# A change to a kernel

A Trainium2 kernel in Tile. Each change is traced through the code before it is run; then its result is given, and at the end why.

## The inputs

From the reference program:

~~~python
D_MODEL = 2048
BATCH = 1
SEQ = 512
DEPTH = 1
N_META = 16
CONV_K = 4
GDN_HEADS = 8
GDN_DK = 128
GDN_DV = 128
GDN_CHUNK = 64
GLA_HEADS = 4
GLA_DK = 128
GLA_DV = 256
GLA_CHUNK = 16
GLA_GATE_RANK = 16
GLA_GATE_NORMALIZER = 16.0
GDN_QK = GDN_HEADS * GDN_DK
GDN_V = GDN_HEADS * GDN_DV
GLA_QK = GLA_HEADS * GLA_DK
GLA_V = GLA_HEADS * GLA_DV
MIX_WIDTH = GDN_V + GLA_V
D_FF = -(-8 * D_MODEL // (3 * 256)) * 256
IN_SPLITS = (2 * GDN_QK + GDN_V, GDN_V, GDN_HEADS, GDN_HEADS, GLA_QK, GLA_QK, GLA_V, GLA_V, GLA_GATE_RANK)
D_IN = sum(IN_SPLITS)
IN_OFFSETS = tuple(int(i) for i in np.cumsum(IN_SPLITS)[:-1])
NORM_EPS = 1e-6
kernel_name = "hybrid_gdn_gla_meta_block"
_first_inputs = setup_inputs
_narrow_inputs = setup_inputs
~~~

The reference program's inputs, by name, type and shape:

~~~text
x: float32 [1, 512, 2048]
meta_tokens: float32 [16, 2048]
attn_norm_w: float32 [1, 2048]
w_in: float32 [1, 2048, 7200]
gdn_conv_w: float32 [1, 4, 3072]
gdn_a_log: float32 [1, 8]
gdn_dt_bias: float32 [1, 8]
gdn_norm_w: float32 [1, 128]
gla_gate_w2: float32 [1, 16, 512]
gla_gate_b: float32 [1, 512]
gla_norm_w: float32 [1, 256]
w_out: float32 [1, 2048, 2048]
ffn_norm_w: float32 [1, 2048]
w_gate: float32 [1, 2048, 5632]
w_up: float32 [1, 2048, 5632]
w_down: float32 [1, 5632, 2048]
final_norm_w: float32 [2048]
~~~

## The kernel

This version passes the check below. Parts that the changes do not touch are left out, as marked.

~~~python
import math
from contextlib import ExitStack
import concourse.bass as bass
import concourse.tile as tile
from concourse import mybir
from concourse.masks import make_identity
from concourse._compat import with_exitstack
F32 = mybir.dt.float32
F32R = mybir.dt.float32r
I32 = mybir.dt.int32
AF = mybir.ActivationFunctionType
ALU = mybir.AluOpType
AX = mybir.AxisListType.X
PSUM = bass.MemoryType.PSUM
DRAM = bass.MemoryType.DRAM
P = 128
D = 2048
KT = D // P
NM = 16
T = 512
NT = T // P
L = NM + T
HL = L // 2
DFF = 5632
EPS = 1e-6
GH, DK = 8, 128
LH = 4
O_Q, O_K, O_V, O_Z, O_A = 0, 1024, 2048, 3072, 4096
O_LQ, O_LK, O_LV, O_LR, O_LO = 4112, 4624, 5136, 6160, 7184
NCH = 5
AR = 21
TB = 11
RAW = 2
WB = 3
DMA_NS = (500, 3500)
SEM_NS = 140
WARM = 9
ORDER = "q0 k0 a0 v0 q1 k1 v1 q2 k2 v2 q3 k3 v3 Q0 V0 V1 Q1 V2 V3 z0 z1 z2 z3 R0 R1 R2 R3"
ZC = 1
EAGER = 1
LATE = 3
SPARE = 2
LIM = 6500
SP_CONV = 2
SP_GLA = 2
SQ = 1
SG = 1
INV = 2
PTB = 8
UB = 3
N2S = 22
KBLK = (12, 12, 10, 6, 4)
CS = [NM] + [P] * 4
CO = [0] + [NM + P * i for i in range(4)]
# ... lines 55 to 57 left out
    dma = 0.0
    chain = 0.0
class Paced:
    def __init__(self, eng, clock, fixed, rate):
        self.eng, self.clock, self.fixed, self.rate = eng, clock, fixed, rate
        self.end = 0.0
# ... lines 64 to 86 left out
):
    nc = tc.nc
    clock = Clock()
    V, A, G, PE, SP = (Paced(*a) for a in (
# ... lines 91 to 93 left out
    LN_EXP = "natural_log_exp_and_others"
    def pool(stack, name, **kw):
        return stack.enter_context(tc.tile_pool(name=name, bufs=kw.pop("bufs", 1), **kw))
    const = pool(ctx, "const")
    wp = pool(ctx, "wp")
# ... lines 99 to 106 left out
    def pd(name):
        return psD.tile([P, 512], F32, name=name, tag="d")
    def pm(name):
        return psM.tile([P, 512], F32, name=name, tag="m")
    live, promised = [0], [0]
    def ta(name, w=L):
        live[0] += 1
        return ar.tile([P, 536], F32, name=name, tag="a")[:, 0:w]
    def tb(name, dt=F32):
        return mx.tile([P, 2, P], dt, name=name, tag="b", bufs=TB)
    def two(ap):
        return ap.rearrange("p (h c) -> p h c", h=2)
    def flat(ap):
        return ap.rearrange("p a b -> p (a b)")
    tasks = []
    lim = [LIM]
    def tick():
        for t in list(tasks):
            if max(V.end, A.end) > clock.now + lim[0]:
                break
            if t[1] <= clock.now:
                step(t)
        clock.chain = clock.now
    def step(t):
        clock.chain = clock.now
        clock.dma = 0.0
        t[1] = math.inf
        try:
            t[1] = (next(t[0]) or 0) + max(clock.chain, clock.dma)
        except StopIteration:
            tasks.remove(t)
    def spawn(gen):
        tasks.append([gen, 0])
    def drain():
        while tasks:
            clock.now += 500
            tick()
    def need(ok):
        stop = clock.now + 1e6
        while not ok():
            assert clock.now < stop
            clock.now += 200
            tick()
    hooks = []
    flags = set()
    def until(f):
        while f not in flags:
            yield
    def free(n):
        live[0] -= n
    def room(n, spare):
        while live[0] + n > AR - spare:
            yield
    def room_now(n):
        promised[0] -= n
        need(lambda: live[0] + n <= AR)
    held = {}
    def acquire(tag, n=1):
        while held.get(tag, 0) >= n:
            yield
        held[tag] = held.get(tag, 0) + 1
    def release(tag):
        held[tag] -= 1
    granules = []
    state = {"dma": 0, "split": 0}
    def grow(i):
        while len(granules) <= i and jobs:
            next_job()
    def fetch(i, eng=A):
        grow(i)
        while state["dma"] <= min(i, len(granules) - 1):
            g = granules[state["dma"]]
            pl, tag, n = g.get("place", (None, "raw", RAW))
            g["raw"] = (pl or wp).tile([P, g["kk"], g["cols"]], F32, name="raw", tag=tag, bufs=n)
            for ap, c in g["loads"]:
                eng.dma_start(out=g["raw"][:, :, c:c + ap.shape[-1]], in_=ap)
            state["dma"] += 1
    def split(i):
        grow(i)
        while state["split"] <= min(i, len(granules) - 1):
            fetch(state["split"])
            g = granules[state["split"]]
            state["split"] += 1
            raw = g.pop("raw")
            if "split" in g:
                g["w"] = g["split"](raw)
                continue
            last_split()
            h = wp.tile([P, g["kk"], g["cols"]], F32R, name="wh", tag="wh", bufs=WB)
            l = wp.tile([P, g["kk"], g["cols"]], F32R, name="wl", tag="wl", bufs=WB)
            A.copy(out=h, in_=raw)
            V.tensor_tensor(out=l, in0=raw, in1=h.bitcast(F32), op=ALU.subtract)
            g["w"] = (h, l)
    def run_granules(a, b):
        for i in range(a, b):
            g = granules[i]
            split(i + WB - 2)
            fetch(i + WB + RAW - 2)
            for n, u in enumerate(g["units"]):
                u(*g["w"])
                clock.chain = clock.now
                if n == (5 if hooks else 0):
                    split(i + WB - 1)
                if hooks:
                    hooks.pop(0)()
                else:
                    tick()
            split(i + WB - 1)
            g.pop("w", None)
            if g["after"]:
                g["after"]()
    A.preload_act_table_set(LN_EXP)
    ident = const.tile([P, P], F32, name="ident")
    make_identity(nc, ident)
    onesR = const.tile([P, P], F32R, name="onesR")
    ones = onesR.bitcast(F32)
    one_c = const.tile([P, 1], F32, name="one_c")
    V.memset(one_c, 1.0)
    V.tensor_copy(out=onesR, in_=one_c.to_broadcast([P, P]))
    eps_c = const.tile([P, 1], F32, name="eps_c")
    V.memset(eps_c, EPS)
    eps_q = const.tile([P, 1], F32, name="eps_q")
    V.memset(eps_q, EPS * DK)
    colA = const.tile([P, P], F32, name="colA")
    colB = const.tile([P, 8], F32, name="colB")
    rowsA, rowsB = flat(tb("rowsA"))[:, 0:P], tb("rowsB")
    rowsB = flat(rowsB)[:, 0:P]
    mt = [mx.tile([P, 4, 2, P], F32, name="nt", tag="nt", bufs=2).rearrange("p a b c -> p (a b c)") for _ in range(2)]
    A.dma_start(out=rowsA[96:112], in_=attn_w.rearrange("o (r c) -> (o r) c", c=P))
    A.dma_start(out=rowsA[112:128], in_=ffn_w.rearrange("o (r c) -> (o r) c", c=P))
    A.dma_start(out=rowsA[0:96], in_=conv_w.rearrange("o i (t c) -> (o i t) c", c=P))
    for g in range(2):
        A.dma_start(out=mt[g][0:NM], in_=meta[:, 1024 * g:1024 * g + 1024])
    aw = colA[:, 96:112]
    fw = colA[:, 112:128]
    gdnw = colB[:, 0:1]
    tri = mx.tile([P, P], F32, name="tri")
    suR = mx.tile([P, P], F32R, name="suR")
    su = suR.bitcast(F32)
    hi64 = mx.tile([P, 1], F32, name="hi64")
    rowm = mx.tile([P, NCH], F32, name="rowm")
    bd32 = mx.tile([P, P], F32, name="bd32")
    lm = {s: mx.tile([P, 64], F32, name=f"lm{s}") for s in (1, 2, 4, 8, 16, 32, 64)}
    alog_b = mx.tile([P, GH], F32, name="alog_b")
    dtb_b = mx.tile([P, GH], F32, name="dtb_b")
    z64 = mx.tile([P, 2, P], F32, name="z64")
    z128 = mx.tile([P, 2, P], F32, name="z128")
    idd = dram.tile([33, 32], F32, name="idd", tag="idd", bufs=1)
    ntms = [mx.tile([32, 2, 32], F32, name=f"ntm{i}") for i in range(2)]
    def t_consts():
        G.affine_select(out=tri, in_=ones, pattern=[[1, P]], compare_op=ALU.is_ge, fill=0.0, base=0,
                        channel_multiplier=-1)
        G.tensor_tensor(out=suR, in0=ones, in1=tri, op=ALU.subtract)
        V.memset(hi64, 0.0)
        V.memset(hi64[64:128], 1.0)
# ... lines 262 to 267 left out
        def blocks(dst, step, w):
            n, m = dst.shape[1:]
            G.affine_select(out=dst, in_=ones[:, 0:n * m].rearrange("p (n m) -> p n m", m=m),
                            pattern=[[-step, n], [0, m]], compare_op=ALU.is_ge, fill=0.0, base=0, channel_multiplier=1)
            G.affine_select(out=dst, in_=dst, pattern=[[step, n], [0, m]], compare_op=ALU.is_ge, fill=0.0,
                            base=w - 1, channel_multiplier=-1)
        blocks(bd32.rearrange("p (n m) -> p n m", m=32), 32, 32)
        yield
        for s in (1, 2, 4, 8, 16, 32, 64):
            blocks(lm[s].rearrange("p (n s) -> p n s", s=s), 2 * s, s)
            yield
        V.memset(rowsB, 0.0)
        SP.dma_start(out=rowsB[0:1], in_=gdn_w)
        SP.dma_start(out=rowsB[1:3], in_=gla_w.rearrange("o (r c) -> (o r) c", c=P))
        SP.dma_start(out=rowsB[3:7], in_=gate_b.rearrange("o (r c) -> (o r) c", c=P))
        SP.dma_start(out=alog_b, in_=a_log[0].partition_broadcast(P))
        SP.dma_start(out=dtb_b, in_=dt_bias[0].partition_broadcast(P))
        SP.dma_start(out=idd[0:32, :], in_=ident[0:32, 0:32])
        SP.dma_start(out=idd[32:33, :], in_=ident[64:65, 0:32])
        yield
        cps = pm("cps")
        PE.transpose(out=cps[:, 0:P], in_=rowsB, identity=ident)
        V.tensor_copy(out=colB, in_=cps[:, 0:8])
        flags.add("consts")
    def rstd_of(dst, ssq, n):
        A.activation(out=dst, in_=ssq, func=AF.Ln, bias=eps_c[0:ssq.shape[0]], scale=1.0 / n)
        A.activation(out=dst, in_=dst, func=AF.Exp, scale=-0.5)
    def row_bcast(*jobs):
        for _, cols, dg in jobs:
            n, t = cols.shape
            V.tensor_tensor(out=dg[0:n, 0:t * n].rearrange("p (t n) -> p t n", n=n),
                            in0=ident[0:n, None, 0:n].to_broadcast([n, t, n]),
                            in1=cols.unsqueeze(2).to_broadcast([n, t, n]), op=ALU.mult)
        yield
        for dst, cols, dg in jobs:
            n, t = cols.shape
            ps = pm("rb")
            mm(out=ps[:, 0:t * n], lhsT=ones[0:n, :], rhs=dg[0:n, 0:t * n], start=True, stop=True)
            V.tensor_copy(out=dst, in_=ps[:, 0:t * n])
    nA = [npA.tile([P, 8, L], F32R, name=f"nA{i}") for i in range(2)]
    nB = [npB.tile([P, 8, L], F32R, name=f"nB{i}") for i in range(2)]
    def nk(k):
        return [(nA if k < 8 else nB)[i][:, k % 8, :] for i in range(2)]
    R1 = const.tile([P, L], F32, name="R1")
    xv = x.rearrange("b (t p) d -> p (b t) d", p=P)
    ssq = const.tile([P, NT, 4], F32, name="ssq")
    ssm4 = const.tile([NM, 4], F32, name="ssm4")
    ssm = const.tile([NM, 1], F32, name="ssm")
    rs4 = const.tile([P, NT], F32, name="rs4")
    xq = [[ta(f"x{g}_{t}", 512) for t in range(NT)] for g in range(4)]
    def load_x(g):
        for t in range(NT):
            SP.dma_start(out=xq[g][t], in_=xv[:, t, 512 * g:512 * g + 512])
    def n_meta():
        mps = pm("mps")
        for k in range(KT):
            PE.transpose(out=mps[:, NM * k:NM * k + NM], in_=mt[k // 8][0:NM, P * (k % 8):P * (k % 8) + P],
                         identity=ident[0:NM, 0:NM])
        mtmp = flat(tb("mtmp")).rearrange("p (k c) -> p k c", c=NM)
        V.tensor_tensor(out=mtmp, in0=mps[:, 0:256].rearrange("p (k c) -> p k c", c=NM),
                        in1=aw.unsqueeze(2).to_broadcast([P, KT, NM]), op=ALU.mult)
        for i, n in enumerate((nA, nB)):
            A.copy(out=n[0][:, :, 0:NM], in_=mtmp[:, 8 * i:8 * i + 8, :])
            V.tensor_tensor(out=n[1][:, :, 0:NM], in0=mtmp[:, 8 * i:8 * i + 8, :],
                            in1=n[0][:, :, 0:NM].bitcast(F32), op=ALU.subtract)
    n_done = [0]
    def n_tile(k):
        ps = pm("xT")
        for t in range(NT):
            PE.transpose(out=ps[:, P * t:P * t + P], in_=xq[k // 4][t][:, P * (k % 4):P * (k % 4) + P],
                         identity=ident)
        h, l = nk(k)
        A.activation(out=h[:, NM:L], in_=ps, func=AF.Copy, scale=aw[:, k:k + 1])
        V.scalar_tensor_tensor(out=l[:, NM:L], in0=ps, scalar=aw[:, k:k + 1], in1=h[:, NM:L].bitcast(F32),
                               op0=ALU.mult, op1=ALU.subtract)
        n_done[0] = k + 1
    def junk():
        return mx.tile([P, L], F32, name="sg1", tag="sg1", bufs=SG)[:, 0:512]
    def x_sq(g, t):
        A.activation(out=junk(), in_=xq[g][t], func=AF.Square, accum_out=ssq[:, t, g:g + 1])
    def m_sq(g):
        A.activation(out=junk()[0:NM], in_=mt[g // 2][0:NM, 512 * (g % 2):512 * (g % 2) + 512], func=AF.Square,
                     accum_out=ssm4[:, g:g + 1])
    def t_norm():
        V.tensor_reduce(out=rs4, in_=ssq, axis=AX, op=ALU.add)
        V.tensor_reduce(out=ssm, in_=ssm4, axis=AX, op=ALU.add)
        rstd_of(rs4, rs4, D)
        rstd_of(ssm, ssm, D)
        yield
        yield from row_bcast((R1[:, 0:NM], ssm, mx.tile([P, L], F32, name="dg", tag="sg1", bufs=SG)),
                             (R1[:, NM:L], rs4, mx.tile([P, L], F32, name="dg", tag="sq", bufs=SQ)))
        flags.add("R1")
    w_in_v = w_in[0].rearrange("(k p) c -> p k c", p=P)
    def job(loads, evac, full=True, cols=256, mw=P, kk=4, after=None, mid=None, begin=None, hv=None):
        nct = max(1, cols // P)
        hv = hv or ([(0, HL), (HL, L)] if full else [(NM, L)])
        bank = {}
        def unit(ct, k, i):
            def f(wh, wl):
                if k == 0:
                    if ct == 0 and begin:
                        begin()
                    bank[ct] = [pd("dn") for _ in hv]
                w_h, w_l = (w[:, i, mw * ct:mw * ct + mw] for w in (wh, wl))
                need(lambda: k < n_done[0])
                n_h, n_l = nk(k)
                for lhs, mov, pi in ((w_h, n_h, 0), (w_h, n_l, 1), (w_l, n_h, 2)):
                    for hi, (a, b) in enumerate(hv):
                        mm(out=bank[ct][hi][0:mw, 0:b - a], lhsT=lhs, rhs=mov[:, a:b],
                           start=(k == 0 and pi == 0), stop=(k == KT - 1 and pi == 2))
                if k == KT - 1:
                    need(lambda: "R1" in flags)
                    for hi, (a, b) in enumerate(hv):
                        evac(ct, bank[ct][hi][0:mw, 0:b - a], a, b)
            return f
        for g in range(KT // kk):
            granules.append(dict(
                loads=[(w_in_v[:, kk * g:kk * g + kk, c0:c0 + w], c) for c0, w, c in loads], kk=kk, cols=cols,
                units=[unit(ct, kk * g + i, i) for ct in range(nct) for i in range(kk)],
                after=after if g == KT // kk - 1 else mid if g == KT // kk // 2 - 1 else None))
    def r1_evac(dst):
        def ev(ct, ps, a, b):
            V.tensor_tensor(out=dst[ct][:, a:b], in0=ps, in1=R1[0:ps.shape[0], a:b], op=ALU.mult)
        return ev
    tokc = mx.tile([P, NCH, 32], F32, name="tokc")
    gT = mx.tile([P, NCH, GH], F32, name="gT")
    gTH = mx.tile([P, NCH, GH], F32R, name="gTH")
    gTL = mx.tile([P, NCH, GH], F32R, name="gTL")
    bT = mx.tile([P, NCH, GH], F32, name="bT")
    t1 = mx.tile([P, NCH, GH], F32, name="t1")
    t2 = mx.tile([P, NCH, GH], F32, name="t2")
    nea = mx.tile([P, GH], F32, name="nea")
    exg = mx.tile([P, 3, NCH, GH], F32, name="exg")
    neg_egc = mx.tile([P, NCH, GH], F32, name="neg_egc")
    abT = mx.tile([64, L], F32, name="abT")
    def ab_job():
        hv = [(0, HL), (HL, L)]
        bank = []
        def split_ab(raw):
            w = wp.tile([P, 8, 64], F32R, name="wab", tag="wh", bufs=WB)
            A.copy(out=w[:, :, 0:32], in_=raw)
            V.tensor_tensor(out=w[:, :, 32:64], in0=raw, in1=w[:, :, 0:32].bitcast(F32), op=ALU.subtract)
            return (w,)
        def unit(k):
            def f(w):
                if k == 0:
                    bank.extend(pd("dn") for _ in hv)
                n_h, n_l = nk(k)
                for rows, mov, first in ((32, n_l, False), (64, n_h, False)) if k else ((64, n_h, True), (32, n_l, False)):
                    for ps, (a, b) in zip(bank, hv):
                        mm(out=ps[0:rows, 0:HL], lhsT=w[:, k % 8, 0:rows], rhs=mov[:, a:b], start=first,
                           stop=(k == KT - 1 and rows == 64))
                if k == KT - 1:
                    for ps, (a, b) in zip(bank, hv):
                        V.tensor_tensor(out=abT[:, a:b], in0=ps[0:64, 0:HL], in1=R1[0:64, a:b], op=ALU.mult)
                    spawn(t_ab())
            return f
        for g in range(2):
            granules.append(dict(
                loads=[(w_in_v[:, 8 * g:8 * g + 8, c0:c0 + 16], c) for c0, c in ((O_LO, 0), (O_A, 16))],
                kk=8, cols=32, split=split_ab, units=[unit(8 * g + i) for i in range(8)], after=None))
    def t_ab():
        yield from until("consts")
        V.memset(tokc, 0.0)
        ps = pm("abt")
# ... lines 433 to 436 left out
        V.tensor_copy(out=tokc[0:NM, 0, :], in_=halves[0:NM, 0, 0:32])
        V.tensor_copy(out=tokc[:, 1:NCH, :], in_=halves[:, 1:NCH, 0:32])
        V.tensor_tensor(out=tokc[0:NM, 0, :], in0=tokc[0:NM, 0, :], in1=halves[0:NM, 0, 32:64], op=ALU.add)
        V.tensor_tensor(out=tokc[:, 1:NCH, :], in0=tokc[:, 1:NCH, :], in1=halves[:, 1:NCH, 32:64], op=ALU.add)
        bc = lambda ap: ap[:, None, :].to_broadcast([P, NCH, GH])
        V.tensor_tensor(out=t1, in0=tokc[:, :, 16:24], in1=bc(dtb_b), op=ALU.add)
        yield
        A.activation(out=t2, in_=t1, func=AF.Abs)
        A.activation(out=t2, in_=t2, func=AF.Exp, scale=-1.0)
        A.activation(out=t2, in_=t2, func=AF.Ln, bias=one_c)
        A.activation(out=nea, in_=alog_b, func=AF.Exp)
        A.activation(out=bT, in_=tokc[:, :, 24:32], func=AF.Exp, scale=-1.0)
        yield
        V.scalar_tensor_tensor(out=t1, in0=t1, scalar=0.0, in1=t2, op0=ALU.max, op1=ALU.add)
        V.scalar_tensor_tensor(out=t1, in0=t1, scalar=-1.0, in1=bc(nea), op0=ALU.mult, op1=ALU.mult)
        V.tensor_tensor(out=gT, in0=t1, in1=rowm.unsqueeze(2).to_broadcast([P, NCH, GH]), op=ALU.mult)
        V.tensor_scalar(out=bT, in0=bT, scalar1=1.0, scalar2=None, op0=ALU.add)
        V.reciprocal(out=bT, in_=bT)
        V.tensor_copy(out=gTH, in_=gT)
        V.tensor_tensor(out=gTL, in0=gT, in1=gTH.bitcast(F32), op=ALU.subtract)
        yield
        ps = pm("gc")
        for i, m in enumerate((tri, su, ones)):
            mm(out=ps[:, 40 * i:40 * i + 40], lhsT=m, rhs=flat(gT), start=True, stop=True)
        A.activation(out=exg.rearrange("p i c h -> p (i c h)"), in_=ps[:, 0:120], func=AF.Exp)
        V.tensor_scalar(out=neg_egc, in0=exg[:, 0], scalar1=-1.0, scalar2=None, op0=ALU.mult)
        flags.add("ab")
    OM = [None] * 16
    mixd = dram.tile([KT, P, T], F32, name="mixd", tag="mixd", bufs=1)
    def t_silu(t, w):
        yield from acquire("sg1", SG)
        sg = mx.tile([P, L], F32, name="sg1", tag="sg1", bufs=SG)[:, 0:w]
        A.activation(out=sg, in_=t, func=AF.Abs)
        yield
        A.activation(out=sg, in_=sg, func=AF.Exp, scale=-1.0)
        A.activation(out=sg, in_=sg, func=AF.Ln, bias=one_c)
        yield
        V.scalar_tensor_tensor(out=sg, in0=t, scalar=0.0, in1=sg, op0=ALU.min, op1=ALU.subtract)
        yield
        A.activation(out=sg, in_=sg, func=AF.Exp)
        yield
        V.tensor_tensor(out=t, in0=t, in1=sg, op=ALU.mult)
        release("sg1")
    def squares(t, w):
        sH = mx.tile([P, L], F32R, name="sqH", tag="sqH", bufs=SQ)[:, 0:w]
        sL = mx.tile([P, L], F32R, name="sqL", tag="sqL", bufs=SQ)[:, 0:w]
        sq = mx.tile([P, L], F32, name="sq", tag="sq", bufs=SQ)[:, 0:w]
        A.activation(out=sq, in_=t, func=AF.Square)
        A.copy(out=sH, in_=sq)
        yield
        V.tensor_tensor(out=sL, in0=sq, in1=sH.bitcast(F32), op=ALU.subtract)
        return sq, (sH, sL)
    pres = {}
    def gdn_job(j, gi):
        def begin():
            room_now(2)
            pres[j, gi] = [ta("pre", L + 3) for _ in range(2)]
            for p_ in pres[j, gi]:
                G.memset(p_[:, 0:3], 0.0)
        def ev(ct, ps, a, b):
            V.tensor_tensor(out=pres[j, gi][ct][:, 3 + a:3 + b], in0=ps, in1=R1[:, a:b], op=ALU.mult)
        hv = ((NM - 4, 270), (270, L)) if gi == 0 else None
        job([((O_Q, O_K, O_V)[gi] + 256 * j, 256, 0)], ev, begin=begin, hv=hv,
            after=lambda: flags.add(("pre", j, gi)))
    def t_conv(j, gi, h, res):
        t = 8 * gi + 2 * j + h
        yield from until(("pre", j, gi))
        pre = pres[j, gi][h]
        yield from room(1, SP_CONV)
        o = NM if gi == 0 else 0
        w = L - o
        res[h] = ta("acc")
        acc = res[h][:, o:L]
        A.activation(out=acc, in_=pre[:, o:L], func=AF.Copy, scale=colA[:, t:t + 1])
        yield
        for i in range(1, 4):
            V.scalar_tensor_tensor(out=acc, in0=pre[:, o + i:L + i], scalar=colA[:, 24 * i + t:24 * i + t + 1],
                                   in1=acc, op0=ALU.mult, op1=ALU.add)
            yield
        free(1)
        yield from t_silu(acc, w)
        if gi < 2:
            yield from acquire("sq", SQ)
            rs, pair = yield from squares(acc, w)
            yield
            hv = ((0, w),) if gi == 0 else ((0, HL), (HL, L))
            ps = [pm("l2")[:, 0:b - a] for a, b in hv]
            for i, t_ in enumerate(pair):
                for p_, (a, b) in zip(ps, hv):
                    mm(out=p_, lhsT=onesR, rhs=t_[:, a:b], start=(i == 0), stop=(i == 1))
            for p_, (a, b) in zip(ps, hv):
                if gi == 0:
                    A.activation(out=rs[:, a:b], in_=p_, func=AF.Ln, bias=eps_q, scale=float(DK))
                else:
                    A.activation(out=rs[:, a:b], in_=p_, func=AF.Ln, bias=eps_c)
            yield
            A.activation(out=rs, in_=rs, func=AF.Exp, scale=-0.5)
            yield
            V.tensor_tensor(out=acc, in0=acc, in1=rs, op=ALU.mult)
            release("sq")
        flags.add(("conv", j, gi, h))
    def blk(ap, odd):
        return ap.rearrange("p h (a b c) -> p h a b c", a=2, b=2)[:, :, :, odd, :]
    def t_pair(j):
# ... lines 541 to 545 left out
        for gi in range(2):
            for h in range(2):
                yield from until(("conv", j, gi, h))
        flags.add(("qk", j))
        yield from until("ab")
        dn = dram.tile([34, 32, 32], F32, name="dn", tag="dn")
        dy = dram.tile([34, 33, 32], F32, name="dy", tag="dy")
        yield from acquire("nt", 2)
        nt = mx.tile([P, 4, 2, P], F32, name="nt", tag="nt", bufs=2)
        ntm = ntms[j % 2]
        PTs = []
        def decays(c):
            n = CS[c]
            g2 = []
            for gx in (gTH, gTL):
                t = tb("g2", F32R)
                G.tensor_tensor(out=t[0:n, :, 0:n], in0=tri[0:n, None, 0:n].to_broadcast([n, 2, n]),
                                in1=gx[0:n, c, hs:hs + 2].bitcast(F32).unsqueeze(2).to_broadcast([n, 2, n]),
                                op=ALU.mult)
                g2.append(t)
            return g2
        g2 = decays(0)
        yield
        for c in range(NCH):
# ... lines 570 to 601 left out
            if c > 0:
                pt = mx.tile([P, 2, P], F32, name="pt", tag="pt", bufs=PTB)
# ... lines 604 to 616 left out
        bl = mx.tile([102, 32, 32], F32, name="bl", tag="bl")
        y = mx.tile([102, 11, 32], F32, name="y", tag="y")
        tmp = mx.tile([102, 128], F32, name="tmp", tag="tmp")
# ... lines 620 to 640 left out
        yc = mx.tile([P, 8, 32], F32, name="yc", tag="yc")
        xc = mx.tile([P, 8, 32], F32, name="xc", tag="xc")
        ym = mx.tile([32, 2, 32], F32, name="ym", tag="ym")
        for b in range(4):
            SP.dma_start(out=yc[32 * b:32 * b + 32], in_=dy[8 * b:8 * b + 8, 0:32].rearrange("x s c -> s x c"))
        SP.dma_start(out=ym, in_=dy[32:34, 0:32].rearrange("x s c -> s x c"))
        yield
        V.transpose(out=flat(xc), in_=flat(yc))
        bdv = bd32.rearrange("p (a b) -> p a b", b=32)
        S = mx.tile([P, 2, P], F32, name="S", tag="S")
        ready = {}
        def prepare(c):
            n, o = CS[c], CO[c]
            if c > 0:
                i = c - 1
                yx = mx.tile([P, 2, 320], F32, name="yx", tag="yx", bufs=2)
# ... lines 657 to 736 left out
        def t_prepare():
            for h in range(2):
                yield from until(("conv", j, 2, h))
            for c in range(NCH):
                if c > 1:
                    yield from until(("scanned", j, c - 2))
                yield from prepare(c)
                yield
                if c == NCH - 1:
                    free(2)
                flags.add(("prepared", j, c))
# ... lines 748 to 781 left out
    def gate_job(base, j, **kw):
        def begin():
            room_now(2)
            zss[base, j] = [ta("zt", T) for _ in range(2)]
        def ev(ct, ps, a, b):
            V.tensor_tensor(out=zss[base, j][ct], in0=ps, in1=R1[:, a:b], op=ALU.mult)
        kw.setdefault("after", lambda: flags.add(("z", base, j)))
        job([((O_Z if base == 0 else O_LR) + 256 * j, 256, 0)], ev, full=False, begin=begin, **kw)
# ... lines 790 to 803 left out
    def gla_qk_job(j):
        def beginq():
            room_now(4)
            lqk[j] = [ta("lq", T) for _ in range(2)], [ta("lk") for _ in range(2)]
        def evq(ct, ps, a, b):
            V.scalar_tensor_tensor(out=lqk[j][0][ct], in0=ps, scalar=float(DK) ** -0.5, in1=R1[:, a:b],
                                   op0=ALU.mult, op1=ALU.mult)
        def evk(ct, ps, a, b):
            V.tensor_tensor(out=lqk[j][1][ct][:, a:b], in0=ps, in1=R1[:, a:b], op=ALU.mult)
        job([(O_LQ + 256 * j, 256, 0)], evq, full=False, begin=beginq)
        job([(O_LK + 256 * j, 256, 0)], evk, after=lambda: flags.add(("lk", j)))
    def gla_v_job(h):
        def begin():
            room_now(2)
            lvs[h] = [ta("lv") for _ in range(2)]
        def ev(ct, ps, a, b):
            V.tensor_tensor(out=lvs[h][ct][:, a:b], in0=ps, in1=R1[:, a:b], op=ALU.mult)
        job([(O_LV + 256 * h, 256, 0)], ev, begin=begin, after=lambda: flags.add(("lv", h)))
    def t_gla(h):
# ... lines 823 to 842 left out
        A.activation(out=e, in_=e, func=AF.Exp, scale=-1.0)
        A.activation(out=e, in_=e, func=AF.Ln, bias=one_c)
        yield
        V.tensor_tensor(out=F, in0=F, in1=e, op=ALU.subtract)
# ... lines 847 to 854 left out
        V.tensor_tensor(out=scv, in0=ps.rearrange("p (c x) -> p c x", x=P),
                        in1=ident[:, None, :].to_broadcast([P, 4, P]), op=ALU.mult)
        yield from acquire("nt", 2)
        kst = mx.tile([P, 4, 2, P], F32, name="nt", tag="nt", bufs=2).rearrange("p a b c -> p (a b c)")
# ... lines 859 to 894 left out
        tot = mx.tile([P, 4], F32, name="tot", tag="tot", bufs=2)
        A.activation(out=tot, in_=F[:, NM + P - 1:L:P], func=AF.Exp, scale=1.0 / 16.0)
        A.activation(out=Gx, in_=Gx, func=AF.Exp, scale=1.0 / 16.0)
        A.activation(out=F[:, NM:L], in_=F[:, NM:L], func=AF.Exp, scale=1.0 / 16.0)
        V.tensor_tensor(out=k, in0=k, in1=Gx, op=ALU.mult)
        V.tensor_tensor(out=q, in0=q, in1=F[:, NM:L], op=ALU.mult)
# ... lines 901 to 909 left out
        def by_token(c):
            n, o = CS[c], CO[c]
            pt = pm("lT")
            for i, t in enumerate((k, v[0], v[1])):
                PE.transpose(out=pt[0:n, P * i:P * i + P], in_=t[:, o:o + n], identity=ident)
            kt, vf = flat(tb("lkt")), flat(tb("lvt"))
            A.copy(out=kt[0:n, 0:P], in_=pt[0:n, 0:P])
            A.copy(out=vf[0:n], in_=pt[0:n, P:3 * P])
            tok[c] = kt, vf
        S = flat(tb("lS"))
# ... lines 920 to 949 left out
    def mix_tile(k, pl, stage):
        h, l = (pl.tile([P, T], F32R, name=f"m{q}{k}") for q in "HL")
        SP.dma_start(out=stage, in_=mixd[k])
        def f():
            A.copy(out=h, in_=stage)
            V.tensor_tensor(out=l, in0=stage, in1=h.bitcast(F32), op=ALU.subtract)
            mH[k], mL[k] = h, l
        return f
# ... lines 958 to 971 left out
    def low_done():
        sNA.close()
        mixA = hbox["mixA"] = pool(sMA, "mixA", side="right")
        def stage():
            return ta("mst", T)
        def t_mixA():
            yield from room(3, 0)
            yield from mix_tiles(range(8), mixA, stage, lambda: free(1))
        spawn(t_mixA())
    jobs = ORDER.split()
    tiles = dict(q=2, k=2, v=2, a=0, Q=4, V=2, z=2, R=2)
# ... lines 983 to 1009 left out
    hbox = {}
    def tok_major(banks, wv, kbase, ktot, cb, pairs, done, new, used=lambda k: None):
        for g in range(ktot // 2):
            def unit(t, i, g=g):
                def f(wh, wl):
                    k = 2 * g + i
                    if k == 0:
                        banks[t] = new()
                    ts = slice(P * t, P * t + P)
                    need(lambda: pairs(k))
                    hi, lo = pairs(k)
                    for pi, (lhs, mov) in enumerate(((hi, wh), (lo, wh), (hi, wl))):
                        mm(out=banks[t], lhsT=lhs[:, ts], rhs=mov[:, i, :],
                           start=(k == 0 and pi == 0), stop=(k == ktot - 1 and pi == 2))
                    if t == NT - 1:
                        used(k)
                    if k == ktot - 1:
                        done(t, cb, banks[t])
                return f
# ... lines 1029 to 1032 left out
    def place():
        pl, tag = places.pop(0)
        return pl.tile([P, T], F32R, name="pl", tag=tag), (pl, tag)
    def t_places(n):
        while len(places) < n:
            yield
    def wo_used(k):
        places.extend([(mix_pool(k), f"m{q}{k}") for q in "HL"])
    ssh = const.tile([P, NT, 4], F32, name="ssh")
    s1c = const.tile([P, NT], F32, name="s1c")
    r2c = const.tile([P, NT], F32, name="r2c")
    R2 = R1[:, 0:T]
    hd = dram.tile([P, NT, D], F32, name="hd", tag="hd", bufs=1)
    def junk2():
        return hbox["st"].tile([P, T], F32, name="jk", tag="jk", bufs=3)
    def wo_done(t, cb, ps):
        need(lambda: ("h", cb) in flags)
        hv = hbox["h"][cb][t]
        V.tensor_tensor(out=hv, in0=hv, in1=ps, op=ALU.add)
        A.activation(out=junk2(), in_=hv, func=AF.Square, accum_out=ssh[:, t, cb:cb + 1])
    def t_h(cb):
        h = hbox["h"][cb] = [hbox["hq"].tile([P, T], F32, name="h", tag=f"h{cb % 2}{t}") for t in range(NT)]
        for t in range(NT):
            A.dma_start(out=h[t], in_=xv[:, t, T * cb:T * cb + T])
            if t % 2:
                yield
        flags.add(("h", cb))
    B = [None] * (KT // 2)
    def t_scale():
        s = s1c
        rstd_of(s, ssh[:, :, 0], T)
        dg = hbox["dg"] = hbox["up"].tile([P, NT, P], F32, name="dgs", tag="dgs")
        V.tensor_tensor(out=dg, in0=ident[:, None, :].to_broadcast([P, NT, P]),
                        in1=s.unsqueeze(2).to_broadcast([P, NT, P]), op=ALU.mult)
        yield
    def norm_steps():
        V.tensor_reduce(out=r2c, in_=ssh, axis=AX, op=ALU.add)
        V.reciprocal(out=s1c, in_=s1c)
# ... lines 1071 to 1073 left out
        V.tensor_tensor(out=r2c, in0=r2c, in1=s1c, op=ALU.mult)
        V.tensor_tensor(out=dg.rearrange("p (t n) -> p t n", n=P), in0=ident[:, None, :].to_broadcast([P, NT, P]),
                        in1=r2c.unsqueeze(2).to_broadcast([P, NT, P]), op=ALU.mult)
# ... lines 1077 to 1079 left out
        V.tensor_copy(out=R2, in_=ps)
        flags.add("R2")
        yield
    def t_n2(cb):
# ... lines 1084 to 1088 left out
        for j in (2 * cb, 2 * cb + 1):
            bt = hbox["up"].tile([P, 4, 256], F32, name="bt", tag="t4", bufs=2)
# ... lines 1091 to 1107 left out
            rt = hbox["up"].tile([P, 4, 256], F32, name="rt", tag="t4", bufs=2)
# ... lines 1109 to 1112 left out
            def high(*names):
                for n in names:
                    (p_, _), src = tiles_[n]
                    A.copy(out=p_[:, 0:256], in_=src)
            def low(*names):
                for n in names:
                    (p_, _), src = tiles_[n]
                    V.tensor_tensor(out=p_[:, 256:512], in0=src, in1=p_[:, 0:256].bitcast(F32), op=ALU.subtract)
# ... lines 1121 to 1146 left out
    KD = DFF // P
    NU = DFF // 128
    actd = dram.tile([KD, P, T], F32, name="actd", tag="actd", bufs=1)
    late = []
    def between():
        clock.chain = clock.now
        if late:
            late.pop(0)()
            clock.chain = clock.now
    def last_split():
        f = hbox.pop("split", None)
        if f:
            f()
    def split_up(raw):
# ... lines 1161 to 1163 left out
        ah = up.tile([P, 2, 3, P], F32R, name="ah", tag="ah", bufs=UB)
        al = up.tile([P, 2, 3, P], F32R, name="al", tag="al", bufs=UB)
        sh = wp.tile([P, 2, 4, P], F32R, name="sh", tag="wh", bufs=WB)
        sl = wp.tile([P, 2, 4, P], F32R, name="sl", tag="wl", bufs=WB)
        s = up.tile([P, 2, 4, P], F32, name="us", tag="us", bufs=2)
        A.copy(out=ah, in_=r[:, :, 1:4, :])
        clock.chain = clock.now
        V.tensor_tensor(out=s[:, :, 0:2, :], in0=r[:, :, 1:3, :], in1=r[:, :, 0:1, :].to_broadcast([P, 2, 2, P]),
                        op=ALU.subtract)
# ... lines 1173 to 1175 left out
        V.tensor_tensor(out=s[:, :, 2, :], in0=s[:, :, 1, :], in1=a11, op=ALU.add)
        between()
        V.tensor_tensor(out=s[:, :, 3, :], in0=a12, in1=s[:, :, 2, :], op=ALU.subtract)
        clock.chain = clock.now
        A.copy(out=sh, in_=s)
        clock.chain = clock.now
        def low():
            V.tensor_tensor(out=al, in0=r[:, :, 1:4, :], in1=ah.bitcast(F32), op=ALU.subtract)
            clock.chain = clock.now
            V.tensor_tensor(out=sl, in0=s, in1=sh.bitcast(F32), op=ALU.subtract)
# ... lines 1186 to 1188 left out
    PRODUCTS = (((5, 5), (2, 1)), ((3, 6), (4, 4)), ((1, 3), (6, 2)), ((0, 0),))
    sgs = {}
    def up_block(n):
        banks = []
        wv, c0 = (w_gate_v, w_up_v)[n % 2], 256 * (n // 2)
        def evac():
            def two_(ps):
                return ps.rearrange("p (a b) -> p a b", a=2)
            if n % 2 == 0:
                need(lambda: "R2" in flags)
                sgs[0] = hbox["up"].tile([P, 4, 256], F32, name="sg", tag="t4", bufs=2)
            cu = sgs[0] if n % 2 == 0 else hbox["up"].tile([P, 4, 256], F32, name="up", tag="t4", bufs=2)
            p1 = hbox["up"].tile([P, 1, 256], F32, name="p1", tag="p1")
# ... lines 1202 to 1221 left out
        def at_end():
            steps = evac()
            late.extend([lambda: next(steps)] * 5)
        for g in range(4):
            def unit(i, b, g=g):
                def f(w):
                    j = 2 * g + i
                    if j == 0:
                        if n == 1 and b == 0:
                            need(lambda: "hT" in flags)
                        banks.append((pd if n % 2 == 0 else pm)("ub"))
                    need(lambda: B[j])
                    for half, (wi, bi) in enumerate(PRODUCTS[b]):
                        (wh, wl), x_ = w[i][wi], B[j][bi][0]
                        out = banks[b][:, 256 * half:256 * half + 256]
                        for pi, (lhs, mov) in enumerate(((wh, x_[:, 0:256]), (wh, x_[:, 256:512]), (wl, x_[:, 0:256]))):
                            mm(out=out, lhsT=lhs, rhs=mov, start=(j == 0 and half == 0 and pi == 0),
                               stop=(j == KT // 2 - 1 and half == len(PRODUCTS[b]) - 1 and pi == 2))
                    if n == NU - 1 and b == 3:
                        places.extend(p_ for _, p_ in B[j])
                return f
# ... lines 1243 to 1252 left out
    ssf = const.tile([P, NT, 4], F32, name="ssf")
    rf = const.tile([P, NT], F32, name="rf")
# ... lines 1255 to 1257 left out
    def dn_done(t, cb, ps):
        need(lambda: ("hf", cb) in flags)
        hv = hbox["hf"][:, t, 512 * cb:512 * cb + 512]
        V.scalar_tensor_tensor(out=hv, in0=ps, scalar=r2c[:, t:t + 1], in1=hv, op0=ALU.mult, op1=ALU.add)
# ... lines 1262 to 1265 left out
        A.activation(out=junk2(), in_=hv, func=AF.Square, accum_out=ssf[:, t, cb:cb + 1])
# ... lines 1267 to 1270 left out
        V.tensor_tensor(out=hv, in0=hv, in1=fwb[:, 512 * cb:512 * cb + 512], op=ALU.mult)
# ... lines 1272 to 1279 left out
    def t_stream(what):
        pend = []
        what = list(what)
        def load(eng):
            src, dst, key = what.pop(0)
            raw = junk2()
            eng.dma_start(out=raw, in_=src)
            pend.append((raw, dst, key, clock.now + DMA_NS[1]))
            clock.dma = 0.0
        for _ in range(3):
            load(SP)
        yield from until("up")
        while what or pend:
            while what and len(pend) < 3:
                load(A)
            raw, dst, key, t = pend.pop(0)
            while clock.now < t:
                yield
            yield from t_places(2)
            (h, ph), (l, pl) = place(), place()
            A.copy(out=h, in_=raw)
            V.tensor_tensor(out=l, in0=raw, in1=h.bitcast(F32), op=ALU.subtract)
            dst[key] = h, l, ph, pl
            yield
    kb = [sum(KBLK[:i]) for i in range(len(KBLK) + 1)]
    LK = kb[-2]
    for k0, k1 in zip(kb[:-2], kb[1:-1]):
        def used(k, k0=k0):
            places.extend(acts[k0 + k][2:])
        for cb in range(4):
            tok_major({}, w_dn_v, k0, k1 - k0, cb, lambda k, k0=k0: (k0 + k in acts) and acts[k0 + k][0:2], dn_done,
                      lambda: pd("dwn"), used if cb == 3 else lambda k: None)
    def run_last():
        for t in range(NT):
            ts = slice(P * t, P * t + P)
            for cb in range(4):
                ps = pm("dwn")
                for k in range(LK, KD):
                    wh, wl = lw[k, cb][0:2]
                    hi, lo = acts[k][0:2]
                    for pi, (lhs, mov) in enumerate(((hi, wh), (lo, wh), (hi, wl))):
                        mm(out=ps, lhsT=lhs[:, ts], rhs=mov, start=(k == LK and pi == 0),
                           stop=(k == KD - 1 and pi == 2))
                dn_last(t, cb, ps)
    rest = granules[:]
    granules.clear()
    with tc.manual_schedule():
        load_x(0)
        fetch(0, SP)
        load_x(1)
        fetch(1, SP)
        load_x(2)
        load_x(3)
        warm = pm("warm")
        ones_w = mx.tile([P, L], F32R, name="ones_w", tag="sqH", bufs=SQ)[:, 0:512]
        V.tensor_copy(out=ones_w, in_=one_c.to_broadcast([P, 512]))
        for _ in range(WARM):
            mm(out=warm, lhsT=onesR, rhs=ones_w, start=True, stop=True)
        clock.now = clock.chain = 0.0
        cps = pm("cps")
        PE.transpose(out=cps[:, 0:P], in_=rowsA, identity=ident)
        V.tensor_copy(out=colA, in_=cps[:, 0:P])
        for k in range(2):
            n_tile(k)
        split(0)
        n_meta()
        for k in range(2, 4):
            n_tile(k)
        squares_left = [lambda g=g, t=t: x_sq(g, t) for g in range(4) for t in range(NT)]
        squares_left[8:8] = [lambda g=g: m_sq(g) for g in range(4)]
        for k in range(4, KT):
            hooks.append(lambda k=k: n_tile(k))
            hooks.append(lambda n=2 if k < 12 else 1: [squares_left.pop(0)() for _ in range(n) if squares_left])
        def start():
            while squares_left:
                squares_left.pop(0)()
            free(16)
            for t in [t_norm(), t_consts()] + [t_pair(j) for j in range(4)]:
                spawn(t)
            tick()
        hooks.append(start)
        for h in range(LH):
            spawn(t_gla(h))
        i = 0
        while jobs or i < state["in"]:
            run_granules(i, i + 1)
            i += 1
        n_in = state["in"]
        run_granules(n_in, n_in + 1)
        drain()
# ... lines 1370 to 1379 left out
        for g in up_granules[2::3]:
            g["place"] = (hbox["up"], "raw", 1)
        places.extend((n2p, f"n{i}") for i in range(N2S))
        def t_mixB():
            yield from mix_tiles(range(8, KT), mixB, junk2, lambda: None)
            yield from t_h(0)
            yield 5000
            yield from t_h(1)
        mix_pool = lambda k: hbox["mixA"] if k < 8 else mixB
        spawn(t_mixB())
        for cb in range(4):
# ... lines 1391 to 1405 left out
        h = hbox["hf"] = dp.tile([P, NT, D], F32, name="hf")
        fwb = hbox["fwb"] = dp.tile([P, D], F32, name="fwb")
        def load_h(cb, eng):
            for t in range(NT):
                eng.dma_start(out=h[:, t, 512 * cb:512 * cb + 512], in_=hd[:, t, 512 * cb:512 * cb + 512])
            flags.add(("hf", cb))
        def t_hf():
            load_h(0, SP)
            while len(acts) < KBLK[0]:
                yield
            for cb in range(1, 4):
                load_h(cb, A)
                yield 5000
            A.dma_start(out=fwb, in_=final_w.partition_broadcast(P))
# ... lines 1420 to 1425 left out
_INS = ['x', 'meta_tokens', 'attn_norm_w', 'w_in', 'gdn_conv_w', 'gdn_a_log', 'gdn_dt_bias', 'gdn_norm_w',
        'gla_gate_w2', 'gla_gate_b', 'gla_norm_w', 'w_out', 'ffn_norm_w', 'w_gate', 'w_up', 'w_down',
        'final_norm_w']
_OUTS = [((1, T, D), 'float32')]
def kernel(**inputs):
# ... lines 1431 to 1437 left out
    for name in _INS:
        a = _np.ascontiguousarray(inputs[name])
        arrays[f"in_{name}_dram"] = a
        args.append(nc.dram_tensor(f"in_{name}_dram", a.shape, _mybir.dt.from_np(a.dtype), kind="ExternalInput").ap())
    for i, (shape, dtype) in enumerate(_OUTS):
        dt = _mybir.dt.from_np(_np.dtype(dtype))
        args.append(nc.dram_tensor(f"out_{i}_dram", shape, dt, kind="ExternalOutput").ap())
# ... lines 1445 to 1450 left out
~~~

## The check

Each version is built for the chip and then run in the instruction-level simulator with its race detector on. The run must end, and the outputs must be finite and agree with the reference within bounds. A version can fail by a data race, a semaphore race, a deadlock, NaN or inf, wrong values, a read of memory that it has not written, or a refusal by the build. The simulator fills memory that was never written with NaN and refuses most reads of bytes that still belong to an earlier tile. Tile gives a tile its slot at its first write; tiles of one tag take their slots in the order in which the code first writes them, while other ready work may be reordered; a deadlock over slots is found when the kernel is built.

## Change 1, to the kernel above

~~~diff
--- before.py
+++ after.py
@@ -191,6 +191,8 @@
             if "split" in g:
                 g["w"] = g["split"](raw)
                 continue
+            if "w" in g:
+                continue
             last_split()
             h = wp.tile([P, g["kk"], g["cols"]], F32R, name="wh", tag="wh", bufs=WB)
             l = wp.tile([P, g["kk"], g["cols"]], F32R, name="wl", tag="wl", bufs=WB)
@@ -200,12 +202,19 @@
     def run_granules(a, b):
         for i in range(a, b):
             g = granules[i]
-            split(i + WB - 2)
-            fetch(i + WB + RAW - 2)
+            first = i == 0 and len(hooks) > 0
+            if not first:
+                split(i + WB - 2)
+                fetch(i + WB + RAW - 2)
             for n, u in enumerate(g["units"]):
                 u(*g["w"])
                 clock.chain = clock.now
-                if n == (5 if hooks else 0):
+                if first:
+                    if n == 4:
+                        split(i + WB - 2)
+                    if n == 5:
+                        fetch(i + WB + RAW - 2)
+                elif n == (5 if hooks else 0):
                     split(i + WB - 1)
                 if hooks:
                     hooks.pop(0)()
@@ -232,12 +241,8 @@
     rowsA, rowsB = flat(tb("rowsA"))[:, 0:P], tb("rowsB")
     rowsB = flat(rowsB)[:, 0:P]
     mt = [mx.tile([P, 4, 2, P], F32, name="nt", tag="nt", bufs=2).rearrange("p a b c -> p (a b c)") for _ in range(2)]
-    A.dma_start(out=rowsA[96:112], in_=attn_w.rearrange("o (r c) -> (o r) c", c=P))
-    A.dma_start(out=rowsA[112:128], in_=ffn_w.rearrange("o (r c) -> (o r) c", c=P))
-    A.dma_start(out=rowsA[0:96], in_=conv_w.rearrange("o i (t c) -> (o i t) c", c=P))
-    for g in range(2):
-        A.dma_start(out=mt[g][0:NM], in_=meta[:, 1024 * g:1024 * g + 1024])
-    aw = colA[:, 96:112]
+    rowsC = const.tile([16, P], F32, name="rowsC")
+    aw = const.tile([P, 16], F32, name="aw")
     fw = colA[:, 112:128]
     gdnw = colB[:, 0:1]
     tri = mx.tile([P, P], F32, name="tri")
@@ -277,6 +282,9 @@
             blocks(lm[s].rearrange("p (n s) -> p n s", s=s), 2 * s, s)
             yield
         V.memset(rowsB, 0.0)
+        V.memset(rowsA, 0.0)
+        SP.dma_start(out=rowsA[112:128], in_=ffn_w.rearrange("o (r c) -> (o r) c", c=P))
+        SP.dma_start(out=rowsA[0:96], in_=conv_w.rearrange("o i (t c) -> (o i t) c", c=P))
         SP.dma_start(out=rowsB[0:1], in_=gdn_w)
         SP.dma_start(out=rowsB[1:3], in_=gla_w.rearrange("o (r c) -> (o r) c", c=P))
         SP.dma_start(out=rowsB[3:7], in_=gate_b.rearrange("o (r c) -> (o r) c", c=P))
@@ -287,7 +295,9 @@
         yield
         cps = pm("cps")
         PE.transpose(out=cps[:, 0:P], in_=rowsB, identity=ident)
+        PE.transpose(out=cps[:, P:2 * P], in_=rowsA, identity=ident)
         V.tensor_copy(out=colB, in_=cps[:, 0:8])
+        V.tensor_copy(out=colA, in_=cps[:, P:2 * P])
         flags.add("consts")
     def rstd_of(dst, ssq, n):
         A.activation(out=dst, in_=ssq, func=AF.Ln, bias=eps_c[0:ssq.shape[0]], scale=1.0 / n)
@@ -315,9 +325,9 @@
     ssm = const.tile([NM, 1], F32, name="ssm")
     rs4 = const.tile([P, NT], F32, name="rs4")
     xq = [[ta(f"x{g}_{t}", 512) for t in range(NT)] for g in range(4)]
-    def load_x(g):
+    def load_x(g, a=0, b=512):
         for t in range(NT):
-            SP.dma_start(out=xq[g][t], in_=xv[:, t, 512 * g:512 * g + 512])
+            SP.dma_start(out=xq[g][t][:, a:b], in_=xv[:, t, 512 * g + a:512 * g + b])
     def n_meta():
         mps = pm("mps")
         for k in range(KT):
@@ -383,7 +393,8 @@
         for g in range(KT // kk):
             granules.append(dict(
                 loads=[(w_in_v[:, kk * g:kk * g + kk, c0:c0 + w], c) for c0, w, c in loads], kk=kk, cols=cols,
-                units=[unit(ct, kk * g + i, i) for ct in range(nct) for i in range(kk)],
+                units=[unit(ct, kk * g + i, i) for ct in range(nct) for i in range(kk)] if len(granules) >= KT // kk
+                else [unit(ct, kk * g + i, i) for i in range(kk) for ct in range(nct)],
                 after=after if g == KT // kk - 1 else mid if g == KT // kk // 2 - 1 else None))
     def r1_evac(dst):
         def ev(ct, ps, a, b):
@@ -500,6 +511,7 @@
             after=lambda: flags.add(("pre", j, gi)))
     def t_conv(j, gi, h, res):
         t = 8 * gi + 2 * j + h
+        yield from until("consts")
         yield from until(("pre", j, gi))
         pre = pres[j, gi][h]
         yield from room(1, SP_CONV)
@@ -1324,10 +1336,24 @@
     rest = granules[:]
     granules.clear()
     with tc.manual_schedule():
-        load_x(0)
-        fetch(0, SP)
+        grow(0)
+        g0 = granules[0]
+        raw0 = g0["raw"] = wp.tile([P, 4, 256], F32, name="raw", tag="raw", bufs=RAW)
+        g0["w"] = w0h, w0l = [wp.tile([P, 4, 256], F32R, name="w" + q, tag="w" + q, bufs=WB) for q in "hl"]
+        state["dma"] = 1
+        A.dma_start(out=rowsC, in_=attn_w.rearrange("o (r c) -> (o r) c", c=P))
+        load_x(0, 0, 256)
+        for g in range(2):
+            A.dma_start(out=mt[g][0:NM], in_=meta[:, 1024 * g:1024 * g + 1024])
+        w0v = g0["loads"][0][0]
+        for i in range(2):
+            A.dma_start(out=raw0[:, 2 * i:2 * i + 2, :], in_=w0v[:, 2 * i:2 * i + 2, :])
+        def split0(i):
+            A.copy(out=w0h[:, i, :], in_=raw0[:, i, :])
+            V.tensor_tensor(out=w0l[:, i, :], in0=raw0[:, i, :], in1=w0h[:, i, :].bitcast(F32), op=ALU.subtract)
+        load_x(0, 256, 512)
+        fetch(1, SP)
         load_x(1)
-        fetch(1, SP)
         load_x(2)
         load_x(3)
         warm = pm("warm")
@@ -1337,19 +1363,21 @@
             mm(out=warm, lhsT=onesR, rhs=ones_w, start=True, stop=True)
         clock.now = clock.chain = 0.0
         cps = pm("cps")
-        PE.transpose(out=cps[:, 0:P], in_=rowsA, identity=ident)
-        V.tensor_copy(out=colA, in_=cps[:, 0:P])
-        for k in range(2):
-            n_tile(k)
-        split(0)
+        PE.transpose(out=cps[:, 0:16], in_=rowsC, identity=ident[0:16, 0:16])
+        V.tensor_copy(out=aw, in_=cps[:, 0:16])
+        split0(0)
         n_meta()
-        for k in range(2, 4):
-            n_tile(k)
+        n_tile(0)
+        split0(1)
+        n_tile(1)
         squares_left = [lambda g=g, t=t: x_sq(g, t) for g in range(4) for t in range(NT)]
         squares_left[8:8] = [lambda g=g: m_sq(g) for g in range(4)]
-        for k in range(4, KT):
+        for k in range(2, KT):
             hooks.append(lambda k=k: n_tile(k))
-            hooks.append(lambda n=2 if k < 12 else 1: [squares_left.pop(0)() for _ in range(n) if squares_left])
+            if k < 4:
+                hooks.append(lambda k=k: split0(k))
+            else:
+                hooks.append(lambda n=2 if k < 12 else 1: [squares_left.pop(0)() for _ in range(n) if squares_left])
         def start():
             while squares_left:
                 squares_left.pop(0)()
~~~

### Trace

1. Hunks in order.
   - `split` skips granules that already hold `"w"`.
   - `run_granules` delays granule 0's `split` and `fetch` to units 4 and 5.
   - The constant loads leave the preamble. `rowsC` [16,128] and `aw` [128,16] join `const`, and `aw` is no longer a view of `colA`.
   - `t_consts` zeroes and loads `rowsA`, transposes it into `cps[:, P:2P]` and copies it to `colA`.
   - `load_x` takes a column range.
   - `job` orders its units k-major for the first four granules.
   - `t_conv` waits for `"consts"`.
   - The schedule builds granule 0 by hand (tags `raw`, `wh`, `wl`) and adds `split0`.
   - `rowsC` replaces `rowsA` in the first transpose, and the hooks start at k=2.

2. Does the hand-made granule 0 agree with the state counters? `grow(0)` runs `next_job` (left out). The order begins with `q0`, whose job appends four granules of `kk=4, cols=256`. `g0["w"] = w0h, w0l = [...]` is a chained assignment, so the key holds the two-element list and both names are bound. `state["dma"] = 1` makes `fetch(1, SP)` load only granule 1, which takes the second of two `raw` slots. At unit 4, `split(1)` starts from index 0: `fetch(0)` does nothing, `raw` is popped, no `"split"` key exists, and `"w"` is found, so it continues. Index 1 is then split normally. The counters agree.

3. Slots of `raw`, `wh` and `wl`. `fetch(3)` at unit 5 loads granules 2 and 3. Granule 2 reuses raw0's slot, whose last reader `split0(3)` is written at unit 3. Granule 3 reuses granule 1's slot, read by `split(1)` at unit 4. At the end of granule 0, `split(2)` takes the third of `WB = 3` slots. Granule 3's split then reuses slot 0 in granule 1, after every unit of granule 0. No first write comes before the old tile's last reader in the code, so no cycle over slots appears.

4. Does each unit find its weights and `n` tile? Before the loop come `split0(0)`, `n_tile(0)`, `split0(1)`, `n_tile(1)`, so `n_done = 2`. Granule 0's units are (k0,ct0), (k0,ct1), (k1,ct0), (k1,ct1), (k2,ct0) and so on. The hooks after units 0 to 3 are `n_tile(2)`, `split0(2)`, `n_tile(3)`, `split0(3)`. Unit 4 reads `w[:, 2]` and k=2, both written. Unit 6 reads index 3 and k=3, both written. Middle trip: unit 16 has k=8; hook 2(k-2) for k=9 has index 14, so `n_done` is 10. Last: `n_tile(15)` is hook 26, after granule 3 unit 2, and k=15 is first used at unit 30. No `need` on `n_done` can run out.

5. Is R1 available for the evacuation? There are 14·2+1 = 29 hooks, so `start` runs after granule 3 unit 4. The k=15 units are 6 and 7, whose `need(lambda: "R1" in flags)` ticks the spawned `t_norm`. The square hooks give 8·2+4·1 = 20 calls for 16+4 entries, so `ssq` and `ssm4` are complete. `t_norm` uses `pm` banks while the job holds `pd` banks. The wait ends.

6. Does the k-major order break PSUM accumulation? `bank[0]` and `bank[1]` are separate `pd` tiles, two each. The old order also kept both ct groups open from granule 0 to granule 3, so four tiles stay live. `start` is set only for k=0, pi=0, once per bank. The Trainium skill says a start clears only its own bank's bits, so interleaving separate banks keeps each sum. `begin` still runs once, at k=0 ct=0, with 16+2 ≤ 21 arena tiles. `len(granules)` is read before each append, giving 0 to 3 for q0 only, because `granules.clear()` precedes `grow(0)`.

7. Who writes `aw` before its readers? A DMA fills all 16 rows of `rowsC` (2048/128 = 16). The transpose uses `ident[0:16, 0:16]` and writes `cps[:, 0:16]` on 128 partitions. `V.tensor_copy(out=aw, ...)` precedes `n_meta` and `n_tile(0)`. The form matches the meta transposes, with input and identity at partition 0. Legal and written.

8. Who writes `colA` before its readers? The printed readers are `t_conv`, and `fw` for the later FFN norm. `t_consts` writes `colA` before adding `"consts"`, and `t_conv` now yields until that flag, so its reads come later in code. `fw` has no printed early use, and the FFN stage follows `drain()`. `rowsA` rows 96 to 111 are no longer loaded; would the transpose read NaN there? `V.memset(rowsA, 0.0)` covers all 128 partitions, then the DMAs cover 112:128 and 0:96, so every row is written. Two fp32 transposes share `cps` in disjoint columns, and neither accumulates. Both are read by VectorE after both are written in code, and Tile orders the engines on that bank.

9. Can the added wait in `t_conv` deadlock? The printed parts of `t_consts` only yield and wait for no flag, so ticks carry it to its end. The `room_now` of later jobs ticks as well. No cycle.

10. Partial writes of x and meta. `load_x(0, 0, 256)` feeds `n_tile(0)` and `n_tile(1)`. `load_x(0, 256, 512)` is written before the first `n_tile`, so k=2, k=3 and `x_sq` find their columns. `mt` is written before `n_meta`. `raw0` is loaded in two DMAs covering rows 0:2 and 2:4, and each `split0` reads one row already targeted. Tile supplies the DMA waits.

11. Space. `const` grows by 512+64 = 576 B. Printed tiles of the first phase:
   - arena 21·2144 = 45024
   - nA/nB 67584
   - `raw` 8192
   - `wh`/`wl` 24576
   - old `const` about 4160
   - `mx` about 61024

   The sum is about 210560 B, against about 208 KiB (224 less 16 KiB by the Trainium skill). The new sum is about 211136, with about 1700 left. Tiles in left-out lines could use that remainder, so the total cannot be completed, and a build refusal stays possible but unshown.

12. Weighing. No printed line yields a race, an unwritten read or a stall. The riskiest new access is the late `colA`, closed by `yield from until("consts")`. Next is granule 0's weights, closed by the hook order in step 4. The only open item is the 576 B of space. The forecast is a pass, with a build refusal as the main alternative.

Verdict before the run: it passes the check (chance of passing: 80 in 100).

### Result

The version passed the check. It also gave the right result on a Trainium2 chip.

## Why change 1 passed

A near version deadlocked:

~~~text
DeadlockException: Deadlock detected!
Tile raw_260 (needed by I-261, InstDMACopy from kernel.py::80) is waiting for a slot of tag 'raw' (without tag= or offset=, a tile's tag is its name) of pool 'wp' (bufs=2); all of that tag's slots are held by raw_168, raw_258.
If the tiles on a line above must be live at the same time, raise bufs= for their tag or give some of them another tag.
  line 1466, in kernel: with _tile.TileContext(nc) as tc:
~~~

From that version to this one:

~~~diff
--- before.py
+++ after.py
@@ -203,10 +203,17 @@
         for i in range(a, b):
             g = granules[i]
-            split(i + WB - 2)
-            fetch(i + WB + RAW - 2)
+            first = i == 0 and len(hooks) > 0
+            if not first:
+                split(i + WB - 2)
+                fetch(i + WB + RAW - 2)
             for n, u in enumerate(g["units"]):
                 u(*g["w"])
                 clock.chain = clock.now
-                if n == (5 if hooks else 0):
+                if first:
+                    if n == 4:
+                        split(i + WB - 2)
+                    if n == 5:
+                        fetch(i + WB + RAW - 2)
+                elif n == (5 if hooks else 0):
                     split(i + WB - 1)
                 if hooks:
~~~

The easiest place to break was tag `raw`, with two slots (the message prints `bufs=2`). `raw0` takes one slot and `fetch(1, SP)` the other. `raw0` stays in use until `split0(2)` and `split0(3)`, which are written only as hooks after units 1 and 3.

In the near version, `split(i + WB - 2)` and `fetch(i + WB + RAW - 2)` ran before unit 0. `split(1)` releases granule 1's raw tile, but `fetch(3)` opens granules 2 and 3. The message has `raw_260` waiting while `raw_168` and `raw_258` hold both slots. Likely `raw_168` is `raw0`, `raw_258` is granule 2 and `raw_260` is granule 3. Granule 3's load then waits for `raw0`, whose last readers are written after that load under `tc.manual_schedule()`, and its `A.copy` calls share the queue of a default `fetch`.

`if not first:` skips that early pair. `split(1)` now comes at `n == 4` and `fetch(3)` at `n == 5`, both after the hook `split0(3)`. Both old tiles then have all their readers written before granules 2 and 3 claim slots. The rule on slots is the message's: a tile waits until a slot of its tag is released. The order of first writes comes from the code.

The trace in hindsight. The forecast was right. Step 3 decided it: it placed `split0(3)` at unit 3, `split(1)` at unit 4 and `fetch(3)` at unit 5, which is the order the near version lacked. Step 12 ranked `colA` as riskiest, while the near run shows the `raw` order was the place that breaks.

The recounts hold: 29 hooks, 20 square entries, `n_tile(15)` at index 26, first use of k=15 at unit 30, and 211136 bytes with small tiles rounded to 32.

The pass settles the space left open in step 11, and the left-out parts of `t_consts` behind step 9. The stated run on the chip was right too.

To carry over. When a change splits one tile's readers into later hooks under `tc.manual_schedule()`, check that every prefetch of the same tag that needs its slot and shares a queue with those readers is written after the last of those hooks, counting the tag's slots.
